# A change to a kernel

A Trainium2 kernel in Tile. Each change is traced through the code before it is run; then its result is given, and at the end why.

## The inputs

From the reference program:

~~~python
D_MODEL = 1024
BATCH = 1
SEQ = 2048
DEPTH = 1
D_MIX = D_MODEL
D_REC = D_MIX // 2
D_ATT = D_MIX - D_REC
N_LRU_BLOCKS = 8
LRU_BLOCK = D_REC // N_LRU_BLOCKS
LRU_C = 8.0
CONV_WIDTH = 4
HEAD_DIM = 64
N_HEADS = D_ATT // HEAD_DIM
DILATED_PATTERNS = ((128, 1), (512, 4), (2048, 16))
ROPE_THETA = 10000.0
NORM_EPS = 1e-6
NEG_INF = -1e30
D_IN_PROJ = 2 * D_REC + 4 * D_ATT
SPLIT_IDX = (D_REC, 2 * D_REC, 2 * D_REC + D_ATT, 2 * D_REC + 2 * D_ATT, 2 * D_REC + 3 * D_ATT)
DEPTH_2 = 2
GRID_W = 64
CTX_LEN = 256
BRANCH = 256
MIX_WIDTH = 4 * BRANCH
CONV_K = 3
ATT_HEADS = 4
ATT_KV_HEADS = 2
Q_BLOCK = 128
HG_HEADS = 4
HG_DK = BRANCH // HG_HEADS
HG_DV = BRANCH // HG_HEADS
HG_CHUNK = 64
FN_GROUPS = 4
FN_DIM = BRANCH // FN_GROUPS
EPS = 1e-6
IN_SPLITS = (256, 256, 256, 256,
             256, 128, 128, 256,
             256, 256, 256, 256, 256,
             256, 256)
IN_COLS = 3584
_drawn_inputs = setup_inputs
def setup_inputs(seed=0):
    out = dict(first_inputs(seed))
    for name, value in second_inputs(seed + 1).items():
        if name != "x":
            out[name + "_2"] = value
    return out
def setup_inputs(seed=0):
    import zlib
    import numpy as np
    out = dict(_drawn_inputs(seed))
    spreads = {}
    factors = {'conv_b': 3.954,
     'b_rg_a': 30.417,
     'b_rg_x': 8.0,
     'ctx_2': 8.0,
     'c_ctx_2': 8.0,
     'b_mod_2': 2.754,
     'q_norm_g_2': 8.0,
     'k_norm_g_2': 8.0,
     'hgrn_lb_2': 6.21,
     'hgrn_norm_g_2': 4.027}
    for name, (base, spread) in spreads.items():
        noise = np.random.default_rng([zlib.crc32(name.encode()), seed]).standard_normal(out[name].shape)
        drawn = base * np.exp(spread * noise) if base else spread * noise
        out[name] = __import__('jax').numpy.asarray(drawn.astype(out[name].dtype))
    for name, factor in factors.items():
        out[name] = (out[name] * factor).astype(out[name].dtype)
    return out
~~~

## The kernel

This version passes the check below. Parts that the changes do not touch are left out, as marked.

~~~python
from contextlib import ExitStack
import numpy as np
import concourse.bass as bass
import concourse.tile as tile
from concourse import mybir
F32 = mybir.dt.float32
F32R = mybir.dt.float32r
BF16 = mybir.dt.bfloat16
I32 = mybir.dt.int32
AF = mybir.ActivationFunctionType
ALU = mybir.AluOpType
AX = mybir.AxisListType
PSUM = bass.MemoryType.PSUM
DRAM = bass.MemoryType.DRAM
S = 2048
D = 1024
CT = 256
T2 = S + CT
KD = D // 128
# ... lines 20 to 27 left out
def two_parts(x):
    x = np.asarray(x, np.float64)
    hi = rnd12(x.astype(np.float32))
    lo = rnd12((x - hi).astype(np.float32))
    return np.stack([hi, lo])
def constants():
# ... lines 34 to 43 left out
    for d in range(2):
# ... lines 45 to 47 left out
        for m in (8, 16):
            t = i.reshape(-1, 2, m)[:, later].reshape(-1)[None]
            row.append((s_ // (2 * m) == t // (2 * m)) & ((s_ // m) % 2 == 1 - later))
        ms.append(np.concatenate(row, 1))
# ... lines 52 to 80 left out
    for s, sc in enumerate((1 / np.sqrt(S * 64.0), 1 / np.sqrt(CT * 64.0))):
        for q, m in enumerate((np.cos(a), np.sin(a))):
# ... lines 83 to 86 left out
def cols(a):
# ... lines 88 to 91 left out
PARAMS = [
    ("b_ada", 24), ("norm_pre", 8), ("norm_post", 8), ("conv_b", 4), ("b_rg_a", 4), ("b_rg_x", 4), ("lam", 4),
# ... lines 94 to 102 left out
NPAR = _at
def lay_out(x, c, positions, w_ada, b_ada, norm_pre, norm_post, w_in, conv_w, conv_b, w_rg_a, b_rg_a, w_rg_x, b_rg_x,
# ... lines 105 to 110 left out
    a["c1"] = np.ascontiguousarray(c.reshape(KD, 128).T)[:, :, None].copy()
    a["c2"] = np.ascontiguousarray(np.stack([c_2.reshape(KD, 128).T, c_ctx_2.reshape(KD, 128).T], 2))
    a["w_ada"] = np.ascontiguousarray(w_ada[0])
# ... lines 114 to 131 left out
    for nm, v in (
        ("b_ada", b_ada), ("norm_pre", norm_pre), ("norm_post", norm_post), ("conv_b", conv_b), ("b_rg_a", b_rg_a),
# ... lines 134 to 141 left out
    ):
        p[:, PAT[nm]] = cols(v)
    a["par"] = p
    return a
class Env:
    pass
def pcopy(nc, out, in_):
    nc.gpsimd.tensor_scalar(out=out, in0=in_, scalar1=1.0, scalar2=0.0, op0=ALU.mult, op1=ALU.add)
def split(env, hi, lo, src, hi_eng="act", lo_eng="dve"):
    nc = env.nc
    if hi_eng == "act":
        nc.scalar.copy(hi, src)
    elif hi_eng == "pool":
        pcopy(nc, hi, src)
    else:
        nc.vector.tensor_copy(hi, src)
    e = nc.gpsimd if lo_eng == "pool" else nc.vector
    e.tensor_tensor(out=lo, in0=src, in1=hi.bitcast(F32), op=ALU.subtract)
def over_tokens(env, out, r, n, rows=128):
    ni = n // 128
    for i in range(ni):
        env.nc.tensor.matmul(out[:, i * 128:(i + 1) * 128], r[:, i:i + 1].to_broadcast([128, rows]), env.ident, start=(i == 0), stop=(i == ni - 1))
def token_cols(env, pool, pp, sq, n, width, heads=1, bufs=1, out=None, tag="st"):
    nc = env.nc
    ni = n // 128
    w = ni * heads
    ind = env.ones[:, 0:1] if heads == 1 else env.blockones
    ps = pp.tile([128, 512], F32, tag=tag, name="ss_ps", bufs=bufs)
    for i in range(ni):
        nc.tensor.matmul(ps[:, i * heads:(i + 1) * heads], sq[:, i * 128:(i + 1) * 128], ind, start=(i == 0), stop=(i == ni - 1))
    a, r, t = (pool.tile([128, 8], F32, tag="tr_" + x, name="tr_" + x, bufs=2)[:, :w] for x in "art")
    if out is not None:
        r = out
    nc.vector.tensor_scalar(out=a, in0=ps[:, :w], scalar1=1.0 / width, scalar2=EPS, op0=ALU.mult, op1=ALU.add)
    nc.vector.tensor_scalar(out=r.bitcast(I32), in0=a.bitcast(I32), scalar1=-0.5, scalar2=float(0x5F3759DF), op0=ALU.mult, op1=ALU.add)
    for _ in range(4):
        nc.vector.scalar_tensor_tensor(out=t, in0=r, scalar=-0.5, in1=r, op0=ALU.mult, op1=ALU.mult)
        nc.vector.tensor_tensor(out=t, in0=t, in1=a, op=ALU.mult)
        nc.vector.scalar_tensor_tensor(out=r, in0=t, scalar=1.5, in1=r, op0=ALU.add, op1=ALU.mult)
    return r
def token_rstd(env, pool, pp, sq, n, width, heads=1, bufs=1, spread=("tr_e", 1), tags=("st", "st")):
    nc = env.nc
    ni = n // 128
    w = ni * heads
    r = token_cols(env, pool, pp, sq, n, width, heads, bufs, tag=tags[0])
    out = pp.tile([128, 512], F32, tag=tags[1], name="rs_ps", bufs=bufs)
    if heads == 1:
        over_tokens(env, out, r, n)
    else:
        e = pool.tile([128, 512], F32, tag=spread[0], name="tr_e", bufs=spread[1])[:, :n]
        nc.vector.tensor_copy(e.rearrange("p (w c) -> p w c", c=64), r.unsqueeze(2).to_broadcast([128, w, 64]))
        for i in range(ni):
            c = slice(i * 128, i * 128 + 128)
            nc.tensor.matmul(out[:, c], e[:, c], env.ident, start=(i == 0), stop=(i == ni - 1))
    return out[:, :n]
# ... lines 197 to 201 left out
    r = pool.tile([128, 16], F32, tag="ts_r", name="ts_r", bufs=2)[:, :ni]
    nc.vector.reciprocal(r, ps[:, :ni])
    return r
def squares(env, pool, xs, n):
    nc = env.nc
    a = pool.tile([128, 2, n], F32, tag="nsa", name="nsa", bufs=1)
    nc.scalar.activation(a, xs[:, 0:2], AF.Square)
    for k in range(2, KD, 2):
        b = pool.tile([128, 2, n], F32, tag="nsb", name="nsb", bufs=2)
        nc.scalar.activation(b, xs[:, k:k + 2], AF.Square)
        nc.gpsimd.tensor_tensor(out=a, in0=a, in1=b, op=ALU.add)
    nc.gpsimd.tensor_tensor(out=a[:, 0], in0=a[:, 0], in1=a[:, 1], op=ALU.add)
    return a[:, 0]
class Squares:
    def __init__(self, env, pool, n):
        self.env, self.pool, self.n, self.sum = env, pool, n, None
    def add(self, x):
        nc = self.env.nc
        if self.sum is None:
            self.sum = self.pool.tile([128, 512], F32, tag="sqs", name="sqs", bufs=2)[:, :self.n]
            nc.scalar.activation(self.sum, x, AF.Square)
        else:
            q = self.pool.tile([128, 512], F32, tag="sq", name="sq", bufs=2)[:, :self.n]
            nc.scalar.activation(q, x, AF.Square)
            nc.gpsimd.tensor_tensor(out=self.sum, in0=self.sum, in1=q, op=ALU.add)
def build_h(env, pool, pp, blocks, between=None):
    nc = env.nc
    todo = None
    for src, n, gb, hi, lo in blocks + [(None, 256, None, None, None)]:
        for t in range(0, n, 256):
            c = slice(t, t + 256)
            ready = None
            if src is not None:
                x = pool.tile([128, KD, 256], F32, tag="nx", name="nx", bufs=3)
                nc.sync.dma_start(out=x, in_=src[:, c].rearrange("(k p) t -> p k t", p=128))
                ready = (x, token_rstd(env, pool, pp, squares(env, pool, x, 256), 256, D, bufs=2), c, gb, hi, lo)
# ... lines 238 to 240 left out
            if todo:
                x_, r_, c_, (gain, bias), hi_, lo_ = todo
                for k in range(KD):
                    nc.vector.scalar_tensor_tensor(out=x_[:, k], in0=x_[:, k], scalar=gain[:, k:k + 1], in1=r_, op0=ALU.mult, op1=ALU.mult)
                    nc.scalar.activation(hi_[:, k, c_], x_[:, k], AF.Identity, bias=bias[:, k:k + 1])
                    nc.vector.scalar_tensor_tensor(out=lo_[:, k, c_], in0=x_[:, k], scalar=bias[:, k:k + 1], in1=hi_[:, k, c_].bitcast(F32), op0=ALU.add, op1=ALU.subtract)
            todo = ready
def build_known(env, alloc, pp, blocks):
    nc = env.nc
    for src, n, (gain, bias), hi, lo, cols in blocks:
        r = pp.tile([128, 512], F32, tag="rs", name="rs_ps", bufs=1)[:, :n]
        with env.tc.high_priority():
            over_tokens(env, r, cols, n)
        for k0 in range(0, KD, 4):
            x = alloc([128, 4, 512])[:, :, :n]
            nc.sync.dma_start(out=x, in_=src[k0 * 128:(k0 + 4) * 128].rearrange("(k p) t -> p k t", p=128))
            for i in range(4):
                k = k0 + i
                nc.vector.scalar_tensor_tensor(out=x[:, i], in0=x[:, i], scalar=gain[:, k:k + 1], in1=r, op0=ALU.mult, op1=ALU.mult)
                nc.scalar.activation(hi[:, k], x[:, i], AF.Identity, bias=bias[:, k:k + 1])
                nc.vector.scalar_tensor_tensor(out=lo[:, k], in0=x[:, i], scalar=bias[:, k:k + 1], in1=hi[:, k].bitcast(F32), op0=ALU.add, op1=ALU.subtract)
def weights(env, pool, w, slots, raw_pool=None, lo_eng="pool"):
# ... lines 263 to 265 left out
    hi = pool.tile([128, KD, 128], F32R, tag="whi", name="whi", bufs=slots)
    lo = pool.tile([128, KD, 128], F32R, tag="wlo", name="wlo", bufs=slots)
    split(env, hi, lo, t, hi_eng="act", lo_eng=lo_eng)
    return hi, lo
def product(env, ps, w, h):
    nc = env.nc
    whi, wlo = w
    hi, lo = h
    for k in range(KD):
        nc.tensor.matmul(ps, whi[:, k], hi(k), start=(k == 0), stop=False)
        nc.tensor.matmul(ps, whi[:, k], lo(k), start=False, stop=False)
        nc.tensor.matmul(ps, wlo[:, k], hi(k), start=False, stop=(k == KD - 1))
def products(env, pss, ws, h):
    nc = env.nc
    hi, lo = h
    for k0 in range(0, KD, KD // 2):
        for ps, (whi, wlo) in zip(pss, ws):
            for k in range(k0, k0 + KD // 2):
# ... lines 284 to 290 stand in the diff
    nc.sync.dma_start(out=cs, in_=cvec)
    sg = pool.tile([128, KD, nv], F32, tag="mod_s", name="mod_s", bufs=2)
    nc.scalar.activation(sg, cs, AF.Sigmoid)
    cz = pool.tile([128, KD, 6, 12], F32, tag="mod_z", name="mod_z", bufs=1)
    nc.vector.memset(cz, 0.0)
    for j in range(J):
        nc.vector.tensor_tensor(out=cz[:, :, j, j * nv:(j + 1) * nv], in0=cs, in1=sg, op=ALU.mult)
# ... lines 298 to 304 stand in the diff
    nc.vector.tensor_copy(row, ps[:J * nv])
    pt = pp.tile([128, 512], F32, tag="mod", name="mod_t", bufs=1)
    m = J * nv
    for i in range(4):
        nc.tensor.transpose(pt[:, i * m:(i + 1) * m], row[:, i * 128:(i + 1) * 128], env.ident[:m, :m])
    c = slice(e0 // 128, e1 // 128)
    nc.vector.tensor_tensor(out=out[:, c].rearrange("p (j i) v -> p i j v", i=4), in0=pt[:, :4 * m].rearrange("p (i j v) -> p i j v", i=4, v=nv),
                            in1=bias[:, c].rearrange("p (j i) -> p i j", i=4).unsqueeze(3).to_broadcast([128, 4, J, nv]), op=ALU.add)
    return out
def gain_bias(env, mod, v, norm, name):
    nc = env.nc
    g = env.const.tile([128, KD], F32, name=name)
    nc.vector.scalar_tensor_tensor(out=g, in0=mod[:, 8:16, v], scalar=1.0, in1=norm, op0=ALU.add, op1=ALU.mult)
    return g, mod[:, 0:8, v], mod[:, 16:24, v]
def silu_of(env, out, ps, tmp):
    env.nc.scalar.activation(tmp, ps, AF.Sigmoid)
    env.nc.vector.tensor_tensor(out=out, in0=tmp, in1=ps, op=ALU.mult)
# ... lines 322 to 344 left out
def rope_angles(env, pool, pos, inv, sgn, cos_dst, sin_dst):
    nc = env.nc
    for t in range(0, S, 512):
# ... lines 348 to 356 left out
        rest = 2 * np.pi
        for bits in (9, 9, 9, 24):
            e = np.floor(np.log2(rest))
            q = 2.0 ** (e - bits + 1)
            part = np.floor(rest / q) * q
            rest -= part
# ... lines 363 to 369 left out
        nc.scalar.activation(n, n, AF.Sin, scale=-1.0, bias=env.halfpi)
        nc.sync.dma_start(out=cos_dst[:, c], in_=n)
def in_proj_1(env, io, scr, mod):
    nc, tc = env.nc, env.tc
    par = env.par
    with ExitStack() as st:
        side = lambda x, n, **kw: st.enter_context(tc.tile_pool(name=n, bufs=1, side=x, reuse_waits="tile", **kw))
# ... lines 377 to 379 left out
        hi = [p.tile([128, KD, 512], F32R, name=f"h_hi{b}") for b, p in enumerate(big)]
        lo = [p.tile([128, KD, 512], F32R, name=f"h_lo{b}") for b, p in enumerate(big)]
        gb = []
        cur = {}
        def mm(w, n, tag="lin", bufs=3):
            ps = pl.tile([128, 512], F32, tag=tag, name="lin_ps", bufs=bufs)
            b = n // 512
            product(env, ps, w, (lambda k: hi[b][:, k], lambda k: lo[b][:, k]))
# ... lines 388 to 414 left out
        V = lambda p: (16 + p, v_tile, (p,))
        G = lambda p: (20 + p, gate_tile, (scr["g1"][p],))
        Q = lambda p: (8 + p, rope_tile, (scr["q1"][p], 0.125))
        K = lambda p: (12 + p, rope_tile, (scr["k1"][p], 1.0))
        def tiles_(*es):
            ws = [weights(env, wp, io["w_in"][e], 3) for e, _, _ in es]
            for n in range(0, S, 512):
                for w, (_, how, args) in zip(ws, es):
                    how(mm(w, n), n, *args)
        with tc.tile_pool(name="i1_k0", bufs=1, side="right", reuse_waits="tile") as wk0, \
                tc.tile_pool(name="i1_n", bufs=1, side="right", reuse_waits="tile") as np_, \
# ... lines 426 to 432 stand in the diff
            tiles_(V(0), G(0), V(1))
        with tc.tile_pool(name="i1_r", bufs=1, side="right", reuse_waits="tile") as rt:
            iv = rt.tile([128, 2], F32, name="iv")
            nc.sync.dma_start(out=iv[:, 0:1], in_=io["invfreq"])
            nc.sync.dma_start(out=iv[:, 1:2], in_=io["sgn"])
            rope_angles(env, rt, io["pos"], iv[:, 0:1], iv[:, 1:2], scr["cos1"], scr["sin1"])
        lp = side("right", "i1_l")
        HS = S // 2
        T = lambda n: lp.tile([128, HS], F32, tag="lru_" + n, name="lru_" + n, bufs=1)
        wga = lp.tile([128, 4, 128], F32, name="wga")
        wgx = lp.tile([128, 4, 128], F32, name="wgx")
        nc.sync.dma_start(out=wga, in_=io["w_rg_a"])
        nc.sync.dma_start(out=wgx, in_=io["w_rg_x"])
        ls = lru_constant(env, par["lam"])
        cw = par["conv_w"]
        with tc.tile_pool(name="i1_k", bufs=1, side="right", reuse_waits="tile") as wk:
            cur.update(wk=wk, bufs=3)
            for x, places in (("cos1", ("xc", "r")), ("sin1", ("i", "g"))):
                cur[x] = [T(t) for t in places]
                for half, t in enumerate(cur[x]):
# ... lines 453 to 460 left out
        def lru(c):
# ... lines 462 to 466 left out
            for half in range(0, S, HS):
                xc, r, i, g = T("xc"), T("r"), T("i"), T("g")
                for n in range(half, half + HS, 512):
# ... lines 470 to 479 left out
                    nc.vector.tensor_scalar(out=x, in0=xa[:, 3:], scalar1=cw[:, 12 + c:13 + c], scalar2=par["conv_b"][:, c:c + 1], op0=ALU.mult, op1=ALU.add)
                    for j in (2, 1, 0):
                        nc.vector.scalar_tensor_tensor(out=x, in0=xa[:, j:j + 512], scalar=cw[:, 4 * j + c:4 * j + c + 1], in1=x, op0=ALU.mult, op1=ALU.add)
                    for wt, dst, b in ((wga, r, "b_rg_a"), (wgx, i, "b_rg_x")):
                        pg = pl.tile([128, 512], F32, tag="gate", name="gate_ps", bufs=2)
                        nc.tensor.matmul(pg, wt[:, c], x, start=True, stop=True)
                        nc.scalar.activation(dst[:, cc], pg, AF.Sigmoid, bias=par[b][:, c:c + 1])
# ... lines 487 to 505 left out
def att_1(env, io, scr):
    nc, tc = env.nc, env.tc
    with ExitStack() as st:
        side = lambda x, n, **kw: st.enter_context(tc.tile_pool(name=n, bufs=1, side=x, reuse_waits="tile", **kw))
# ... lines 510 to 514 left out
        pp = side("left", "a1_p", space=PSUM)
# ... lines 516 to 534 left out
        def prepare(p, hh, made):
# ... lines 536 to 538 left out
            for t in range(0, S, 512):
                c = slice(t, t + 512)
                raws = []
                for src in (scr["q1"][p], scr["k1"][p]):
# ... lines 543 to 545 left out
                    raws.append(raw)
# ... lines 547 to 552 left out
                yield
            mx = T("mx", 48, pool=ap, bufs=2)
            banks = [(0, [(r, toks(16, r, 0, 128), toks(16, r, 0, 128)) for r in range(r0, r0 + 4)]) for r0 in range(0, 16, 4)]
            for pi, (d, R, B) in list(enumerate(PATTERNS))[1:]:
                cells = [(16 * pi + b * R + r, toks(d, r, b, 128), toks(d, r, b - 1 if b else 0, 256 if b else 128)) for b in range(B) for r in range(R)]
                banks += [(pi, cells[k:k + 2]) for k in range(0, 16, 2)]
            for pi, cells in banks:
# ... lines 560 to 562 left out
                for k, (slot, q, ks) in enumerate(cells):
# ... lines 564 to 567 left out
                firsts = [k for k, x in enumerate(cells) if len(range(*x[2].indices(S))) < w]
# ... lines 569 to 574 left out
                yield
# ... lines 576 to 592 left out
            yield
        def head(p, hh, vhl, qs, kh, kl, qm):
            acc = T("acc")
            oa = T("oa")
            def group(items, out_ps, pi, first, last):
                ps = pp.tile([128, 512], F32, tag="s", name="s_ps", bufs=3)
                tot = sum(it_[3] for it_ in items)
                nc.tensor.matmul(ps[:, :tot], idb, mk[:, :tot] if pi else env.mk_own[:, :tot], start=True, stop=False)
                at = 0
                for slot, kc, qc, n, _ in items:
# ... lines 603 to 605 left out
                P = T("P", 512, bufs=3)
# ... lines 607 to 611 left out
                for slot, kc, qc, n, oc in items:
                    v = vhl[pi][:, slot, hh]
                    nc.tensor.matmul(out_ps[:, oc], v, Ph[:, at:at + n], start=first and at == 0, stop=False)
                    nc.tensor.matmul(out_ps[:, oc], v, Pl[:, at:at + n], start=False, stop=last and at + n == tot)
# ... lines 616 to 620 left out
            def bank():
                return pp.tile([128, 512], F32, tag="o", name="o_ps", bufs=2)
            for r0 in range(0, 16, 4):
# ... lines 624 to 626 left out
                yield 0
            for r in range(4):
# ... lines 629 to 631 left out
                yield 1
# ... lines 633 to 635 left out
                yield 1
            for i in range(4):
# ... lines 638 to 641 left out
                yield 2
                g2 = [it(b0 + 1, 256), it(b0 + 3, 128)]
                if i:
                    g2.append((b0 - 1, toks(1, 0, b0 - 1, 128), toks(1, 0, b0, 128), 128, slice(0, 128)))
# ... lines 646 to 648 left out
                yield 2
            rec = sums_recip(env, pool, pm.tile([128, 512], F32, tag="mx", name="den_ps", bufs=2), acc, S)
            for n in range(0, S, 512):
                c = slice(n, n + 512)
                pd = pp.tile([128, 512], F32, tag="o", name="rec_ps", bufs=2)[:64]
                over_tokens(env, pd, rec[:, n // 128:n // 128 + 4], 512, 64)
# ... lines 655 to 662 left out
        env.mk_own = ap.tile([128, 512], BF16, name="mk_own")
        for i in range(4):
            nc.vector.tensor_copy(env.mk_own[:, i * 128:(i + 1) * 128], mk32[:, 0:128])
        def values(p, vhl):
            for d, R, B in PATTERNS:
# ... lines 668 to 678 left out
                vhl.append(vt)
                yield
        made, vhl = [], []
        vals = values(0, vhl)
        for _ in prepare(0, 0, made):
            pass
        for _ in vals:
            pass
        for k in range(8):
            p, hh = divmod(k, 2)
            now, vnow = made, vhl
            made = []
            ahead = prepare(*divmod(k + 1, 2), made) if k < 7 else iter(())
            if hh and p < 3:
                vhl = []
                vals = values(p + 1, vhl)
                next(vals)
            before = 0
            for pi in head(p, hh, vnow, *now):
                for _ in range(AHEAD):
                    next(ahead, None)
                if hh and pi != before:
                    next(vals, None)
                    before = pi
            for _ in ahead:
                pass
AHEAD = 3
def out_proj(env, name, w, y, blocks, groups, gain, epilogue):
    nc, tc = env.nc, env.tc
    with ExitStack() as st:
        side = lambda x, n, **kw: st.enter_context(tc.tile_pool(name=name + n, bufs=1, side=x, reuse_waits="tile", **kw))
        xp = side("right", "x")
        yp = side("right", "y")
        pool = side("right", "k")
        wp = side("right", "w")
# ... lines 714 to 721 stand in the diff
                for k in range(k0, k1):
                    x = xp.tile([128, 512], F32, tag="ox", name="ox", bufs=8)[:, :n]
                    nc.sync.dma_start(out=x, in_=y[k][:, t0:t0 + n])
# ... lines 725 to 752 stand in the diff
    ctx_all = l == 0
    with ExitStack() as st:
        side = lambda x, n, **kw: st.enter_context(tc.tile_pool(name=f"i2{l}_{n}", bufs=1, side=x, reuse_waits="tile", **kw))
        big = [side("left", "b0")]
        nx = [side("left", "n")]
        big += [side("left", f"b{b}") for b in range(1, 5)]
        n2 = side("left", "n2")
        nx0 = nx[0]
        nx.append(n2)
        def large(sh, place=None):
            nx.reverse()
            return (place or nx[1]).tile(sh, F32, tag="nx", name="nx", bufs=1)
# ... lines 765 to 767 left out
        npp = side("right", "np", space=PSUM)
        pl = side("left", "pl", space=PSUM)
        W = io["w_in_2"][l]
        NB = [(0, 512), (512, 512), (1024, 512), (1536, 512), (2048, 256)]
        hi, lo = [], []
        for p, (t, n) in zip(big, NB):
            hi.append(p.tile([128, KD, n], F32R, name=f"h2_hi{t}"))
            lo.append(p.tile([128, KD, n], F32R, name=f"h2_lo{t}"))
        gb = [gain_bias(env, mod, v, par[f"norm_g{l}"], f"gain2{l}{v}") for v in range(2)]
        order = (0, 1, 2, 4, 3)
        build_known(env, large, npp, [(h_src[b], n, gb[t0 // S][:2], hi[b], lo[b], stats[b]) for b, (t0, n) in [(b, NB[b]) for b in order]])
        made = [0, 0]
        def mm(w, t0, n):
            made[0] += 1
            if made[0] <= 15:
                return product_in(npp.tile([128, 512], F32, tag="st", name="lin0_ps", bufs=2), w, t0, n)
            return product_in(pl.tile([128, 512], F32, tag="lin", name="lin_ps", bufs=5), w, t0, n)
        def product_in(ps, w, t0, n):
            b = t0 // 512
            product(env, ps[:, :n], w, (lambda k: hi[b][:, k], lambda k: lo[b][:, k]))
# ... lines 788 to 792 left out
        def plain(dst, ps, t0, n, func=None):
# ... lines 794 to 801 left out
        def tiles_(*es):
            ws = [get(e) for e, _, _ in es]
            for b in order:
                for w, (e, dst, how) in zip(ws, es):
                    if ctx_all or b < 4 or e in (HI, HI + 1, AV, AK):
                        how(dst, mm(w, *NB[b]), *NB[b])
        def conv(p):
            nb = NB[:5 if ctx_all else 4]
# ... lines 810 to 821 left out
            cw = par[f"conv_w{l}"]
# ... lines 823 to 836 left out
        nc.vector.tensor_scalar(out=qg[:, 0:1], in0=par[f"qk_g{l}"][:, 0:1], scalar1=0.125, scalar2=None, op0=ALU.mult)
        nc.vector.tensor_scalar(out=qg[:, 1:2], in0=par[f"qk_s{l}"][:, 0:1], scalar1=0.125, scalar2=None, op0=ALU.mult)
        nc.vector.tensor_copy(qg[:, 2:3], par[f"qk_g{l}"][:, 1:2])
        nc.vector.tensor_copy(qg[:, 3:4], par[f"qk_s{l}"][:, 1:2])
        def normed_rope(dst, ps, t0, n):
# ... lines 842 to 848 left out
            r = token_rstd(env, n2, npp, r, n, 64, heads=2, bufs=2, spread=("nsb", 2))
# ... lines 850 to 861 left out
        def by_token(dst, ps, t0, n):
            v, vt = (wk.tile([128, 512], F32, tag="ev", name="ev", bufs=4)[:, :n] for _ in range(2))
            nc.scalar.copy(v, ps[:, :n])
            pt = npp.tile([128, 512], F32, tag="st", name="v_tp", bufs=2)
# ... lines 866 to 869 left out
        def recurrence(p):
# ... lines 871 to 874 left out
            for t0, n in NB:
# ... lines 876 to 933 left out
        hi_of = lambda p: scr["hi"][:, p * 128:(p + 1) * 128]
# ... lines 935 to 947 left out
def att_2(env, io, scr, l):
    nc, tc = env.nc, env.tc
    par = env.par
    NK = T2 // 128
    NB = [(0, 512), (512, 512), (1024, 512), (1536, 512), (2048, 256)]
    with ExitStack() as st:
        pool, pool2 = (st.enter_context(tc.tile_pool(name=f"a2{l}{x}", bufs=1, side="left", reuse_waits="tile")) for x in "ab")
        pp = st.enter_context(tc.tile_pool(name=f"a2{l}_p", bufs=1, space=PSUM, side="left", reuse_waits="tile"))
# ... lines 956 to 966 left out
        def keys(g):
            own, oth = slice(g * 64, g * 64 + 64), slice(64 - g * 64, 128 - g * 64)
            khs = []
            for b, (t0, n) in enumerate(NB):
# ... lines 971 to 975 left out
                khs.append(kh)
            return khs
        def low_keys(g, khs):
            own = slice(g * 64, g * 64 + 64)
            ks = []
            for b, (t0, n) in enumerate(NB):
# ... lines 982 to 986 left out
                ks.append((khs[b], kl))
# ... lines 988 to 995 left out
        def maxima(qs, qm, khs, t0, n):
            k0 = 0 if t0 < S else S
            chunks = [(k, min(512, T2 - k)) for k in range(k0, T2, 512)]
# ... lines 999 to 1001 left out
            for i in range(ni):
                for j, pair in enumerate(pairs):
                    pss = []
                    for k, kn in pair:
                        ps = pp.tile([128, 512], F32, tag="st", name="mx_ps", bufs=2)
                        nc.tensor.matmul(ps[:, :kn], qs[:, i * 128:(i + 1) * 128], khs[k // 512][:, :kn], start=True, stop=True)
                        pss.append(ps)
                    if len(pair) == 2:
                        a = T("mxa", bufs=2)
                        nc.scalar.copy(a, pss[0])
                        nc.vector.tensor_tensor_scan(out=a, data0=a, data1=pss[1], initial=NEG, op0=ALU.max, op1=ALU.max)
                        nc.vector.tensor_copy(mx[:, i, j:j + 1], a[:, 511:512])
                    else:
                        nc.vector.tensor_reduce(out=mx[:, i, j:j + 1], in_=pss[0][:, :kn], op=ALU.max, axis=AX.X)
# ... lines 1016 to 1022 left out
            pt = pp.tile([128, 512], F32, tag="st", name="mt_ps", bufs=2)
# ... lines 1024 to 1026 left out
        def head(g, hh, qs, qm, keys, t0, n):
            kt0 = 0 if t0 < S else S // 128
            acc = T("acc", bufs=2)
            po = pp.tile([128, 512], F32, tag="o", name="o_ps", bufs=1)
            for kt in range(kt0, NK):
                kh, kl = (x[:, kt % 4 * 128:kt % 4 * 128 + 128] for x in keys[kt // 4])
                ps = pp.tile([128, 512], F32, tag="s", name="s_ps", bufs=2)
                nc.tensor.matmul(ps[:, :n], kh, qs[:, :n], start=True, stop=False)
                nc.tensor.matmul(ps[:, :n], kl, qm[:, :n], start=False, stop=True)
                P = T("P", bufs=3)
# ... lines 1037 to 1043 left out
                nc.tensor.matmul(po[:, :n], vhl[:, kt, g], Ph[:, :n], start=(kt == kt0), stop=False)
                nc.tensor.matmul(po[:, :n], vhl[:, kt, g], Pl[:, :n], start=False, stop=(kt == NK - 1))
            rec = sums_recip(env, pool, pp.tile([128, 512], F32, tag="st", name="den_ps", bufs=2), acc, n)
            pd = pp.tile([128, 512], F32, tag="st", name="rec_ps", bufs=2)[:64, :n]
            over_tokens(env, pd, rec, n, 64)
            ol, gt = (T(x, bufs=b, rows=64)[:, :n] for x, b in (("ol", 2), ("gt", 1)))
            nc.scalar.copy(ol, po[64:128, :n])
            nc.sync.dma_start(out=gt, in_=scr["az"][g][hh * 64:hh * 64 + 64, t0:t0 + n])
            nc.vector.tensor_tensor(out=ol, in0=ol, in1=po[0:64, :n], op=ALU.add)
            nc.vector.tensor_tensor(out=ol, in0=ol, in1=pd, op=ALU.mult)
            nc.gpsimd.tensor_tensor(out=ol, in0=ol, in1=gt, op=ALU.mult)
            nc.sync.dma_start(out=scr["y2"][2 + g][hh * 64:hh * 64 + 64, t0:t0 + n], in_=ol)
# ... lines 1056 to 1062 stand in the diff
                    qs, qm = queries(hh, q, n)
                    maxima(qs, qm, khs, t0, n)
                    ks = ks or low_keys(g, khs)
                    vhl = vhl or values()
                    if todo:
                        head(*todo)
                        yield
                    todo = (g, hh, qs, qm, ks, t0, n)
        head(*todo)
def hgrn_bounds(env, lbp):
    nc = env.nc
    t = lambda n: env.const.tile([128, 2, 2], F32, name="lb_" + n)
    x = lbp.rearrange("p (d l a) -> p d l a", d=2, l=2)
    m, e0, e1, z, p0, p1 = t("m"), t("e0"), t("e1"), t("z"), t("p0"), t("p1")
    nc.vector.tensor_tensor(out=m, in0=x[:, :, 0], in1=x[:, :, 1], op=ALU.max)
    nc.vector.tensor_tensor(out=e0, in0=x[:, :, 0], in1=m, op=ALU.subtract)
    nc.vector.tensor_tensor(out=e1, in0=x[:, :, 1], in1=m, op=ALU.subtract)
    nc.scalar.activation(e0, e0, AF.Exp)
    nc.scalar.activation(e1, e1, AF.Exp)
    nc.vector.tensor_tensor(out=z, in0=e0, in1=e1, op=ALU.add)
    nc.vector.reciprocal(z, z)
    nc.vector.tensor_tensor(out=p0, in0=e0, in1=z, op=ALU.mult)
    nc.vector.tensor_tensor(out=p1, in0=e1, in1=z, op=ALU.mult)
# ... lines 1086 to 1092 left out
def hgrn(env, io, scr, l):
    nc, tc = env.nc, env.tc
    par = env.par
    segs = [(S // 128, CT // 128, l == 0), (0, S // 128, True)]
    with ExitStack() as st_:
# ... lines 1098 to 1103 left out
        for b in list(range(S // 128, T2 // 128)) + list(range(S // 128)):
            nc.sync.dma_start(out=vts[b], in_=scr["hi"][b * 128:(b + 1) * 128])
        seen = set()
        by = lambda x, j: x.rearrange("p (g j) -> p g j", j=j)
# ... lines 1108 to 1110 left out
        def direction(d):
            E, L = (0, 1) if d == 0 else (1, 0)
            P = lambda sh, name, pool=(own, other)[d]: pool.tile(sh, F32, name=f"{name}{d}")
            st = P([128, 2, 128], "st", pool)
            nc.vector.memset(st, 0.0)
# ... lines 1116 to 1118 left out
            blocks = []
            for c0, n, wo in segs:
                bl = [(c0 + c, min(4, n - c), wo) for c in range(0, n, 4)]
                blocks += bl if d == 0 else bl[::-1]
            def bank(i, *sh):
                return psp.tile([128, 512], F32, tag=f"l{i % 2}", name="l_ps", bufs=1)
            def near(Kt, n):
                for j, (c, a) in enumerate((c, a) for c in range(n) for a in range(2)):
# ... lines 1127 to 1165 left out
            for c0, n, wo in blocks:
# ... lines 1167 to 1172 left out
                K = get("K", scr["hK"])
# ... lines 1174 to 1180 left out
                for m in (4, 8, 16, 32, 64):
# ... lines 1182 to 1192 left out
                    pn = pool.tile([128, 1024 // (2 * m)], F32, tag=f"p{2 * m}_{d}", name=f"p{2 * m}", bufs=1)[:, :g]
                    mul(pn, pv[:, :, 0], pv[:, :, 1])
                    pm = pn
                chain = lambda name: psp.tile([128, 512], F32, tag="st", name=name, bufs=1)
                for j in (range(0, n, 2) if d == 0 else range(n - 2, -1, -2)):
                    pair = [(c, a) for c in (j, j + 1) for a in range(2)]
                    pt = chain("kt_ps")
                    for i, (c, a) in enumerate(pair):
# ... lines 1201 to 1204 left out
                    for i, (c, a) in enumerate(pair):
# ... lines 1206 to 1211 left out
                    for c in ((j, j + 1) if d == 0 else (j + 1, j)):
                        if wo:
                            for a in range(2):
                                oc = slice((c - j) * 256 + a * 128, (c - j) * 256 + a * 128 + 128)
                                nc.tensor.matmul(po[:, oc], st[:, a], Q[:, c, a], start=True, stop=False)
                                for h in range(2):
                                    nc.tensor.matmul(po[rows[h], oc], vts[c0 + c][:, a * 128 + h * 64:a * 128 + h * 64 + 64],
                                                     at[:, c, a, h], start=False, stop=True)
                        for a in range(2):
                            nc.vector.scalar_tensor_tensor(out=st[:, a], in0=st[:, a], scalar=pm[:, 2 * c + a:2 * c + a + 1],
# ... lines 1222 to 1230 left out
                yield
        for _ in zip(direction(0), direction(1)):
            yield
        for i, t0 in enumerate(range(0, T2 if l == 0 else S, 256)):
            fs = (first, other)[i % 2].tile([128, 2, 512], F32, tag=f"K{i % 2}", name="fs", bufs=1)
            sq, r = fs[:, 0], fs[:, 1]
# ... lines 1237 to 1240 left out
            nc.scalar.activation(by_a(sq), o, AF.Square)
            rs = token_rstd(env, pool, psp, sq, 512, 64, heads=2, tags=("st", f"l{i % 2}"))
            for a in range(2):
                x = r[:, a * 256:a * 256 + 256]
                nc.vector.scalar_tensor_tensor(out=x, in0=x, scalar=par[f"hg_g{l}"][:, a:a + 1], in1=rs[:, a * 256:a * 256 + 256], op0=ALU.mult, op1=ALU.mult)
# ... lines 1246 to 1248 left out
            if t0 % 1024 == 768:
                yield
def fourier(env, io, scr, l):
    nc, tc = env.nc, env.tc
    with ExitStack() as st:
        pool = st.enter_context(tc.tile_pool(name=f"fo{l}", bufs=1, side="right", reuse_waits="tile"))
        pp = st.enter_context(tc.tile_pool(name=f"fo{l}_p", bufs=1, space=PSUM, side="right", reuse_waits="tile"))
# ... lines 1256 to 1264 left out
        for a in range(2):
# ... lines 1266 to 1284 left out
            folds.append(fo)
        ps = pp.tile([128, 512], F32, tag="z", name="mid_ps", bufs=1)
# ... lines 1287 to 1289 left out
        ys = [pool.tile([128, S], F32, tag="u", name="y", bufs=2) for _ in range(2)]
        for par_, pair in enumerate(((2, 0), (3, 1))):
            sines = []
            for q in pair:
                tab = []
                for h in range(2):
                    tb = pool.tile([128, 4, 512], F32R, tag="tab", name="tab", bufs=3)
                    nc.gpsimd.dma_start(out=tb, in_=io["dft"][h, :, q])
                    tab.append(tb)
                zh = pool.tile([128, 4, 256], F32R, tag="zh", name="zh", bufs=2)
                zl = pool.tile([128, 4, 256], F32R, tag="zl", name="zl", bufs=2)
                for nt in range(0, 4, 2):
                    ps = pp.tile([128, 512], F32, tag="z", name="z_ps", bufs=1)
# ... lines 1303 to 1309 left out
                for a in range(2):
                    ac = slice(a * 128, a * 128 + 128)
                    ps = pp.tile([128, 512], F32, tag="r", name="r_ps", bufs=1)
# ... lines 1313 to 1319 left out
                    if q >= 2:
                        qs = pool.tile([128, 512], F32, tag="qs", name="qs", bufs=3)
                        nc.scalar.copy(qs, ps)
                        sines.append(qs)
# ... lines 1324 to 1326 left out
                    if par_ == 0:
                        V(out=y[:, 2046:1024:-2], in0=ps[:, 1:], in1=qs[:, 1:], op=ALU.add)
                        pm = pp.tile([128, 512], F32, tag="pm", name="pm_ps", bufs=1)
# ... lines 1330 to 1337 left out
                yield
# ... lines 1339 to 1345 left out
        if l == 0:
            tabs = []
            for h in range(2):
                tb = pool.tile([128, 4, 512], F32R, tag="tab", name="tabc", bufs=3).rearrange("p (q i) (j c) -> p q (i j) c", q=2, j=2)
                nc.gpsimd.dma_start(out=tb[:, :, 0:2], in_=io["dft_c"][h])
                tabs.append(tb)
# ... lines 1352 to 1354 left out
            for a in range(2):
                u = pool.tile([128, CT], F32, tag="zg", name="uc", bufs=2)
                nc.sync.dma_start(out=u, in_=scr["fu"][a][:, S:T2])
                us.append(u)
            for q in range(2):
                ps = pp.tile([128, 512], F32, tag="z", name="zc_ps", bufs=1)
# ... lines 1361 to 1367 left out
            for a in range(2):
                ac = slice(a * 128, a * 128 + 128)
                ps = pp.tile([128, 512], F32, tag="z", name="yc_ps", bufs=1)
                steps = [(x, y_, q, nt) for q in range(2) for nt in range(2) for x, y_ in ((ch, 0), (ch, 1), (cl, 0))]
                for i, (x, y_, q, nt) in enumerate(steps):
# ... lines 1373 to 1377 left out
def mixed(first, others, steps):
    rest = (x for o in others for x in o)
    due = 0
    for _ in first:
        due += steps
        while due >= 1:
            next(rest, None)
            due -= 1
    for _ in rest:
        pass
RATE = (1, 1)
def build(tc, io, out):
    nc = tc.nc
    env = Env()
    env.nc, env.tc = nc, tc
    with ExitStack() as st:
        env.const = st.enter_context(tc.tile_pool(name="const", bufs=1))
        dram = st.enter_context(tc.tile_pool(name="scratch", bufs=1, space=DRAM))
        K = lambda n, sh, dt=F32: env.const.tile(sh, dt, name=n)
        env.ident = K("ident", [128, 128])
        nc.sync.dma_start(out=env.ident, in_=io["ident"])
        env.blockones = K("blockones", [128, 2])
        nc.sync.dma_start(out=env.blockones, in_=io["blockones"])
        env.ones = K("ones", [128, 2])
        nc.vector.memset(env.ones, 1.0)
        env.eps = K("eps", [128, 1])
        nc.vector.memset(env.eps, EPS)
        env.halfpi = K("halfpi", [128, 1])
        nc.vector.memset(env.halfpi, float(np.pi / 2))
        par = K("par", [128, NPAR])
        nc.sync.dma_start(out=par, in_=io["par"])
        env.par = {n: par[:, sl] for n, sl in PAT.items()}
        scr = {}
        X = lambda n, sh, dt=F32: dram.tile(sh, dt, name=n)
        for nm, cnt, sh in (("y1", 8, [128, S]), ("q1", 4, [128, S]), ("k1", 4, [128, S]), ("g1", 4, [128, S]), ("m1", 8, [3, S])):
            scr[nm] = [X(f"{nm}_{i}", sh) for i in range(cnt)]
        scr["v1"] = X("v1", [S, 512])
        scr["n1"] = [X(f"n1_{i}", [2, S]) for i in range(8)]
        h1 = [X(f"h1_{b}", [D, 512]) for b in range(S // 512)]
# ... lines 1417 to 1420 left out
        with tc.tile_pool(name="mod_p", bufs=1, space=PSUM, side="right", reuse_waits="tile") as mpp:
            att_1(env, io, scr)
            with tc.tile_pool(name="mod", bufs=1, side="right", reuse_waits="tile") as mp:
                modulation(env, mp, mpp, io["w_ada"], io["c1"], env.par["b_ada"], 1, mod1, 2 * D)
                for l in range(2):
                    modulation(env, mp, mpp, io["w_mod_2"][l], io["c2"], env.par[f"b_mod{l}"], 2, mod2[l])
        stats = [[K(f"stats{l}{b}", [128, 4 if b < 4 else 2]) for b in range(5)] for l in range(2)]
        with tc.tile_pool(name="cs", bufs=1, side="right", reuse_waits="tile") as cp, \
                tc.tile_pool(name="cs_p", bufs=1, space=PSUM, side="right", reuse_waits="tile") as cpp:
            x = cp.tile([128, KD, CT], F32, name="ctx")
            nc.sync.dma_start(out=x, in_=io["ctxT"].rearrange("(k p) t -> p k t", p=128))
            token_cols(env, cp, cpp, squares(env, cp, x, CT), CT, D, out=stats[0][4])
        gp = K("gp", [128, KD])
        nc.vector.tensor_tensor(out=gp, in0=mod1[:, 16:24, 0], in1=env.par["norm_post"], op=ALU.mult)
# ... lines 1435 to 1446 stand in the diff
                nc.sync.dma_start(out=x, in_=io["xT"][e * 128:(e + 1) * 128, c])
                nc.vector.scalar_tensor_tensor(out=m, in0=m, scalar=gp[:, e:e + 1], in1=r, op0=ALU.mult, op1=ALU.mult)
                nc.vector.tensor_tensor(out=x, in0=x, in1=m, op=ALU.add)
                sqh.add(x)
                nc.sync.dma_start(out=h1[t0 // 512][e * 128:(e + 1) * 128], in_=x)
            token_cols(env, pool, pp, sqh.sum, n, D, out=stats[0][t0 // 512])
        out_proj(env, "o1", io["w_out"], scr["y1"], [(t, 512, None) for t in range(0, S, 512)], [(0, 4), (4, 8)], env.par["norm_ra"], epi1)
        env.lb = hgrn_bounds(env, env.par["hgrn_lb"])
        src = h1 + [io["ctxT"]]
        for l in range(2):
            sc = {}
            for nm, cnt, sh in (("y2", 8, [128, T2]), ("hK", 2, [128, T2 // 128, 2, 128]), ("hQ", 2, [128, T2 // 128, 2, 128]),
                                ("hKt", 2, [128, T2 // 128, 2, 128]), ("hU", 2, [128, T2 // 128, 2, 128]), ("hp", 2, [128, T2 // 128, 2, 32]), ("hz", 2, [128, T2]), ("fu", 2, [128, T2]), ("fz", 2, [128, T2]), ("az", 2, [128, T2]), ("aq", 2, [128, T2])):
                sc[nm] = [X(f"{nm}_{l}{i}", sh) for i in range(cnt)]
            for nm, sh in (("ak", [128, T2]), ("av", [T2, 128]), ("hi", [T2, 256])):
                sc[nm] = X(f"{nm}_{l}", sh)
            mod = mod2[l]
            in_proj_2(env, io, sc, l, mod, src, stats[l])
            mixed(att_2(env, io, sc, l), [hgrn(env, io, sc, l), fourier(env, io, sc, l)], RATE[l])
            blocks = [(t, 512, 0) for t in range(0, S, 512)] + ([(S, CT, 1)] if l == 0 else [])
            nxt = [X(f"h2_{l}{t}", [D, n]) for t, n, _ in blocks]
# ... lines 1468 to 1474 stand in the diff
                        nc.sync.dma_start(out=x, in_=src[t0 // 512][rows])
                        nc.vector.scalar_tensor_tensor(out=x, in0=ps, scalar=mod[:, 16 + e, v:v + 1], in1=x, op0=ALU.mult, op1=ALU.add)
                        sq.add(x)
                        if l == 0:
# ... lines 1479 to 1484 stand in the diff
                    r = token_rstd(env, pool, pp, sq.sum, n, D)
                    for e, x in enumerate(hs):
                        nc.vector.scalar_tensor_tensor(out=x, in0=x, scalar=env.par["final_g"][:, e:e + 1], in1=r, op0=ALU.mult, op1=ALU.mult)
                        nc.sync.dma_start(out=out[e * 128:(e + 1) * 128, c], in_=x)
            out_proj(env, f"o2{l}", io["w_out_2"][l], sc["y2"], blocks, None, None, epi2)
            src = nxt
def kernel(**inputs):
    import concourse.bacc as bacc
    from concourse.bass_utils import run_bass_kernel_spmd
    arrays = lay_out(**{k: np.asarray(v) for k, v in inputs.items()})
    arrays.update(constants())
    nc = bacc.Bacc("TRN2", target_bir_lowering=False, num_devices=1)
    io = {k: nc.dram_tensor("in_" + k, v.shape, mybir.dt.from_np(v.dtype), kind="ExternalInput").ap() for k, v in arrays.items()}
    out = nc.dram_tensor("out", (D, S), F32, kind="ExternalOutput").ap()
# ... lines 1499 to 1502 left out
~~~

## The check

Each version is built for the chip and then run in the instruction-level simulator with its race detector on. The run must end, and the outputs must be finite and agree with the reference within bounds. A version can fail by a data race, a semaphore race, a deadlock, NaN or inf, wrong values, a read of memory that it has not written, or a refusal by the build. The simulator fills memory that was never written with NaN and refuses most reads of bytes that still belong to an earlier tile. Tile gives a tile its slot at its first write; tiles of one tag take their slots in the order in which the code first writes them, while other ready work may be reordered; a deadlock over slots is found when the kernel is built.

## Change 1, to the kernel above

~~~diff
--- before.py
+++ after.py
@@ -284,7 +284,7 @@
                 nc.tensor.matmul(ps, whi[:, k], hi(k), start=(k == 0), stop=False)
                 nc.tensor.matmul(ps, whi[:, k], lo(k), start=False, stop=False)
                 nc.tensor.matmul(ps, wlo[:, k], hi(k), start=False, stop=(k == KD - 1))
-def modulation(env, pool, pp, w, cvec, bias, nv, out, e0=0, e1=3 * D):
+def modulation(env, pool, pp, w, cvec, bias, nv, out, e0=0, e1=3 * D, ahead=5):
     nc = env.nc
     J = (e1 - e0) // 512
     cs = pool.tile([128, KD, nv], F32, tag="mod_c", name="mod_c", bufs=2)
@@ -298,7 +298,7 @@
     ps = pp.tile([128, 512], F32, tag="mod", name="mod_ps", bufs=1)
     for j in range(J):
         for k in range(KD):
-            wt = pool.tile([128, 512], F32, tag="modw", name="modw", bufs=3)
+            wt = pool.tile([128, 512], F32, tag="modw", name="modw", bufs=ahead)
             nc.sync.dma_start(out=wt, in_=w[k * 128:(k + 1) * 128, e0 + j * 512:e0 + (j + 1) * 512])
             nc.tensor.matmul(ps[:J * nv], cz[:, k, j, :J * nv], wt, start=(j == 0 and k == 0), stop=(j == J - 1 and k == KD - 1))
     row = pool.tile([12, 512], F32, tag="modr", name="modr", bufs=1)[:J * nv]
@@ -426,7 +426,7 @@
                 tc.tile_pool(name="i1_m", bufs=1, side="right", reuse_waits="tile") as mp, \
                 tc.tile_pool(name="i1_np", bufs=1, space=PSUM, side="right", reuse_waits="tile") as npp:
             def modulate():
-                modulation(env, mp, npp, io["w_ada"], io["c1"], par["b_ada"], 1, mod, 0, 2 * D)
+                modulation(env, mp, npp, io["w_ada"], io["c1"], par["b_ada"], 1, mod, 0, 2 * D, ahead=3)
                 gb.extend(gain_bias(env, mod, 0, par["norm_pre"], "gain1")[:2])
             build_h(env, np_, npp, [(io["xT"][:, b * 512:(b + 1) * 512], 512, gb, hi[b], lo[b]) for b in range(S // 512)], modulate)
             cur.update(wk=wk0, bufs=2)
@@ -714,8 +714,8 @@
         pp = side("left", "p", space=PSUM)
         sp = side("left", "s", space=PSUM)
         ws = [weights(env, wp, w[e], KD, lo_eng=("dve", "pool")[e % 2]) for e in range(KD)]
-        def prepare(t0, n):
-            his, los = [], []
+        def prepare(t0, n, his, los):
+            gs = []
             for k0, k1 in groups or [(0, KD)]:
                 xs = []
                 sq = Squares(env, pool, n)
@@ -725,28 +725,50 @@
                     if groups:
                         sq.add(x)
                     xs.append(x)
+                gs.append((k0, k1, xs, groups and token_cols(env, pool, sp, sq.sum, n, 512)))
+            yield
+            for k0, k1, xs, cols in gs:
                 if groups:
-                    r = token_rstd(env, pool, sp, sq.sum, n, 512)
-                for k in range(k0, k1):
+                    r = sp.tile([128, 512], F32, tag="st", name="rs_ps", bufs=1)[:, :n]
+                    over_tokens(env, r, cols, n)
+                for k, x in zip(range(k0, k1), xs):
                     hi, lo = (yp.tile([128, 512], F32R, tag=t, name=t, bufs=11 if groups else 12)[:, :n] for t in ("ohi", "olo"))
-                    x = xs[k - k0]
                     if groups:
                         nc.vector.scalar_tensor_tensor(out=x, in0=x, scalar=gain[:, k:k + 1], in1=r, op0=ALU.mult, op1=ALU.mult)
                     split(env, hi, lo, x)
                     his.append(hi)
                     los.append(lo)
-            return his, los
-        todo = None
-        for blk in blocks + [None]:
-            ready = prepare(*blk[:2]) if blk else None
-            if todo:
-                (t0, n, extra), (his, los) = todo
-                def prods(es, his=his, los=los, n=n):
-                    pss = [pp.tile([128, 512], F32, tag="lin", name="op_ps", bufs=4)[:, :n] for e in es]
-                    products(env, pss, [ws[e] for e in es], (lambda k: his[k], lambda k: los[k]))
-                    return zip(es, pss)
-                epilogue(pool, sp, t0, n, extra, prods)
-            todo = (blk, ready)
+            yield
+        rest = iter(())
+        ahead = None
+        for b, blk in enumerate(blocks):
+            if b == 0:
+                his, los = [], []
+                for _ in prepare(*blk[:2], his, los):
+                    pass
+            else:
+                his, los = ahead
+            t0, n, extra = blk
+            def prods(es, his=his, los=los, n=n):
+                pss = [pp.tile([128, 512], F32, tag="lin", name="op_ps", bufs=4)[:, :n] for e in es]
+                products(env, pss, [ws[e] for e in es], (lambda k: his[k], lambda k: los[k]))
+                return zip(es, pss)
+            nxt = iter(())
+            if b + 1 < len(blocks):
+                ahead = [], []
+                nxt = prepare(*blocks[b + 1][:2], *ahead)
+            next(nxt, None)
+            now = epilogue(pool, sp, t0, n, extra, prods)
+            next(now)
+            for _ in rest:
+                pass
+            next(now)
+            next(nxt, None)
+            next(now)
+            rest = now
+        for _ in rest:
+            pass
+COLUMNS = (range(0, 2), range(2, 6), range(6, 8))
 def in_proj_2(env, io, scr, l, mod, h_src, stats):
     nc, tc = env.nc, env.tc
     par = env.par
@@ -1056,7 +1078,7 @@
         todo = vhl = None
         for g in range(2):
             khs, ks = keys(g), None
-            for t0, n in ([] if l else NB[4:] * (1 - g)) + NB[:4] + ([] if l else NB[4:] * g):
+            for t0, n in (NB[b] for b in ((0, 1, 4, 2, 3), (0, 1, 2, 3, 4))[g] if l == 0 or b < 4):
                 q = T("nq", bufs=2)[:, :n]
                 nc.sync.dma_start(out=q, in_=scr["aq"][g][:, t0:t0 + n])
                 for hh in range(2):
@@ -1435,12 +1457,13 @@
         def epi1(pool, pp, t0, n, extra, prods):
             c = slice(t0, t0 + n)
             mix, sq, sqh = [], Squares(env, pool, n), Squares(env, pool, n)
-            for es in (range(0, 4), range(4, 8)):
+            for es in COLUMNS:
                 for e, ps in prods(es):
-                    m = pool.tile([128, 512], F32, tag="mix", name="mix", bufs=9)
+                    m = pool.tile([128, 512], F32, tag="mix", name="mix", bufs=10)
                     nc.scalar.copy(m, ps)
                     sq.add(m)
                     mix.append(m)
+                yield
             r = token_rstd(env, pool, pp, sq.sum, n, D)
             for e, m in enumerate(mix):
                 x = pool.tile([128, 512], F32, tag="ex", name="ex", bufs=4)
@@ -1468,7 +1491,7 @@
             def epi2(pool, pp, t0, n, v, prods):
                 c = slice(t0 - S * v, t0 - S * v + n)
                 hs, sq = [], Squares(env, pool, n)
-                for es in (range(0, 4), range(4, 8)):
+                for es in COLUMNS:
                     for e, ps in prods(es):
                         x = pool.tile([128, 512], F32, tag="ex", name="ex", bufs=5 if l == 0 else 12)[:, :n]
                         rows = slice(e * 128, (e + 1) * 128)
@@ -1479,6 +1502,7 @@
                             nc.sync.dma_start(out=nxt[t0 // 512][rows], in_=x)
                         else:
                             hs.append(x)
+                    yield
                 if l == 0:
                     token_cols(env, pool, pp, sq.sum, n, D, out=stats[1][t0 // 512])
                 else:
~~~

### Trace

1. The diff, hunk by hunk.
   - `modulation` gains `ahead=5`. Tag `modw` goes from 3 to 5 slots of 2 KiB per partition, and the call inside `in_proj_1` keeps 3.
   - `out_proj.prepare` becomes a generator with two yields. Phase one loads `ox` tiles and runs `token_cols`; phase two runs `over_tokens` into tag `st` and splits into `ohi`/`olo`.
   - The block loop interleaves phase one of block b+1, the column groups of block b, and the tail of block b-1 (`rest`).
   - `COLUMNS` is 2, 4 and 2 output tiles.
   - `att_2` changes the order of its query blocks.
   - `epi1` and `epi2` become generators. Tag `mix` goes from 9 to 10 slots.

2. `modulation`: `wt` is written by a DMA and read by one matmul, in a five-slot rotation. The matmuls still run in j, k order, with `start` only at j = k = 0 and `stop` only at the last one. This adds 4 KiB per partition, in a scope that follows `att_1`. The total of the open pools cannot be formed from the printed lines. Nothing else moves here.

3. Generator protocol. `epi1` yields three times, once per entry of `COLUMNS`, and the loop calls `next(now)` three times, so no StopIteration escapes. The tail runs either through `rest` in the next block or in the last `for _ in rest`. `prepare` yields twice: block 0 is exhausted by a `for`, and later blocks get two `next(nxt, None)` calls. At the second yield `his` and `los` are filled. `prods` binds `his`, `los` and `n` as defaults, so a later block does not alter an earlier closure. At the last block `nxt` is an empty iterator and the default absorbs it.

4. `att_2` order. For l = 0 and g = 0 the blocks are 0, 1, 4, 2, 3; for g = 1 they are 0 to 4. For l = 1 the filter `b < 4` drops block 4. Each block appears once per g, and the `[g]` index is evaluated when the generator is built. The `todo` tuple carries its own `t0, n`. Same work in another order.

5. `ox` and `ohi` counts in o1. Phase one of block 1 needs 8 `ox` slots of 8, and block 0's x tiles were consumed by its splits. Phase two of block 1 wants 8 `ohi` while block 0's 8 are read by columns 6 to 8. With 11 slots, three are free and the fourth waits for those products. The products need `lin` banks (4) that are emptied by copies into `mix`, and none of that depends on the new `ohi`. Ready work may pass the waiting split, so this closes.

6. `mix`, 10 slots: block 0 holds 8 until its tail, block 1 writes 2 in columns 0 to 2, and then the tail frees the 8. Exactly 10 suffice, provided the tail can run.

7. `sqs`, 2 slots, at b = 1. Block 0's `sq.sum` holds one from its columns to its tail. The two sums of `prepare(2)` use the other in turn, each released by its `ss_ps` matmuls. Block 1's `sq.sum` then takes it. The tail of block 0 reads its own sum, frees that slot, and `sqh.sum` takes it. This closes on the same proviso.

8. What of the `tr_r` tiles, which now live across a yield? `token_cols` makes them with `bufs=2`, and the returned `r` is kept in `gs` as `cols`. In o1, groups are (0, 4) and (4, 8), so each `prepare` holds two. Writes in code order:
   - b = 0: `prepare(0)` writes #1 and #2, and its phase two reads both. `prepare(1)` phase one writes #3 and #4. Columns 0 to 2 and 2 to 6 of block 0 write no `tr_r`, and `rest` is empty. Phase two of `prepare(1)` reads #3 and #4 in `over_tokens`. Both slots come free.
   - b = 1: `next(nxt, None)` runs phase one of `prepare(2)`, which writes #5 and #6. Then `next(now)` runs columns 0 to 2 of block 1. Then `for _ in rest: pass` runs the tail of `epi1` for block 0, where `r = token_rstd(env, pool, pp, sq.sum, n, D)` calls `token_cols` with `out` None and writes #7.
   - Only after that does `next(nxt, None)` run phase two of `prepare(2)`, whose `over_tokens(env, r, cols, n)` are the last reads of #5 and #6.

9. Is the epilogue's pool another one? The call is `epilogue(pool, sp, t0, n, extra, prods)`, and `prepare` uses `token_cols(env, pool, sp, ...)`. Same SBUF pool, same tag, two slots. So #7 needs the slot of #5 or #6.

10. Can the scheduler bring the later `over_tokens` forward to release #5? Its target is `sp.tile(..., tag="st", name="rs_ps", bufs=1)`. The tail's `token_rstd` uses `sp` with the default tags ("st", "st") and `bufs=1`. First writes of `st` in code order at b = 1: `ss_ps` for #5, `ss_ps` for #6, `ss_ps` for #7, `rs_ps` of the tail, `ss_ps` for the `sqh` statistics, then `rs_ps` for #5 and `rs_ps` for #6. Tiles of one tag are first written in that order.
    - `rs_ps` for #5 must follow the tail's `rs_ps`.
    - The tail's `rs_ps` is written by matmuls that read #7.
    - #7 cannot be written until #5 or #6 is released.
    - #5 is released only after the matmuls into its `rs_ps`, and #6 comes later still.

    The cycle is closed, and reordering of ready work does not break it. The `st` bank itself adds a second block: there is only one slot.

11. Could the tail's #7 be a tile that is never written? In `token_cols` `r` is replaced only if `out is not None`. The `sqh` call passes `out`, so it takes no `tr_r`; `token_rstd` passes none, so #7 is written by `out=r.bitcast(I32)`. The cycle stands.

12. The second projection: `groups` is None, so `prepare` makes no `tr_r` and no `st` tile, and `cols` is None and unused. For l = 1, `ex` has 12 slots against 8 held plus 2 new. No such cycle there.

13. Weighing. The `tr_r`/`st` cycle in o1 at b = 1 follows from fixed slot counts and first-write order, so it holds on every schedule, and slot deadlocks are found while the kernel is built. The space totals cannot be formed, but the growth is small. The forecast is a deadlock over slots at the build: two live `tr_r` tiles of the block ahead against the epilogue tail's third.

Verdict before the run: it deadlocks (chance of passing: 4 in 100).

### Result

The version deadlocked.

~~~text
DeadlockException: Deadlock detected!
Tile ex_11460 (needed by I-11461, InstDMACopy from kernel.py::1470) is waiting for a slot of tag 'ex' (without tag= or offset=, a tile's tag is its name) of pool 'o1k' (bufs=4); all of that tag's slots are held by ex_11429, ex_11436, ex_11444, ex_11452.
Tile ox_11744 (needed by I-11745, InstDMACopy from kernel.py::724) is waiting for a slot of tag 'ox' (without tag= or offset=, a tile's tag is its name) of pool 'o1x' (bufs=8); all of that tag's slots are held by ox_11261, ox_11265, ox_11270, ox_11275, ox_11302, ox_11306, ox_11311, ox_11316.
Tile tr_r_11408 (needed by I-11411, InstTensorScalarPtr from kernel.py::176) is waiting for a slot of tag 'tr_r' (without tag= or offset=, a tile's tag is its name) of pool 'o1k' (bufs=2); all of that tag's slots are held by tr_r_11286, tr_r_11327.
Tile mix_11614 (needed by I-11615, InstTensorCopy from kernel.py::1463) is waiting for a slot of tag 'mix' (without tag= or offset=, a tile's tag is its name) of pool 'o1k' (bufs=10); all of that tag's slots are held by mix_11022, mix_11026, mix_11131, mix_11136, mix_11141, mix_11146, mix_11251, mix_11256, mix_11393, mix_11397.
Tile op_ps_11684 (needed by I-11686, InstMatmult from kernel.py::284) is waiting for a slot of tag 'lin' of pool 'o1p' (bufs=4); all of that tag's slots are held by op_ps_11514, op_ps_11515, op_ps_11516, op_ps_11517.
If the tiles on a line above must be live at the same time, raise bufs= for their tag or give some of them another tag.
  line 1523, in kernel: with tile.TileContext(nc, schedule_with_timeline_sim=True) as tc:
~~~

## Trying a fix

Steps 8 to 10 found this fault: `tr_r_11408` is the tail's #7, and holders `tr_r_11286` and `tr_r_11327` are #5 and #6. The `ex`, `mix`, `lin` and `ox` waits follow from it. `prepare` needs its own tag for columns kept across the yield.

~~~diff
--- before.py
+++ after.py
@@ -726,5 +726,5 @@
                         sq.add(x)
                     xs.append(x)
-                gs.append((k0, k1, xs, groups and token_cols(env, pool, sp, sq.sum, n, 512)))
+                gs.append((k0, k1, xs, groups and token_cols(env, pool, sp, sq.sum, n, 512, out=pool.tile([128, 4], F32, tag="gcols", name="gcols", bufs=2)[:, :n // 128])))
             yield
             for k0, k1, xs, cols in gs:
~~~

Tag `gcols` holds the two kept results; phase two reads them before the next phase one writes. The tail alone then takes `tr_r`. Each earlier `st` tile is read and freed without the later `rs_ps`, so one bank suffices despite step 10's last sentence. The `sqs` and `mix` orders close with 2 and 10 slots. Two tiny slots join pool `o1k`; its unprinted space total and a hidden later fault remain the risks. Chance of passing: 87 in 100.

The patched version passed the check.

The patched version passed, so slot orders and space close with the two `gcols` slots added. The run does not show which hunk of the change would pass alone, nor which order the scheduler chose, and it was not on a chip. The patch cures the fault for the check: the kept columns no longer hold `tr_r`. It gives up no overlap and no part of the change. The try's statement that `prepare` needs its own tag is too strong: the message also offers a larger `bufs=`, and by the count of step 8 a third `tr_r` slot would break the cycle too, though that was not run.

## Why change 1 failed

The rule is Tile's slot and first-write order, as stated under the check: a tile waits until a slot of its tag is free, and tiles of one tag are first written in code order. Before the change, `token_rstd` in `prepare` read each `tr_r` in `over_tokens` before the code wrote the next. With `out` given, the `tr_r` tile of `token_cols` is never written and takes no slot.

On a chip. The build stops while the instructions are being ordered, so no program exists and nothing reaches a chip.

On a chip. The build stops while the instructions are being ordered, so no program exists and nothing reaches a chip.

The trace in hindsight. Steps 8 to 11 decided it, and they hold except for step 10's closing remark. That remark, that the single `st` slot adds a second block, is not borne out: the message lists no wait on `st`, the patched version passed with that one slot, and the first-write order of the tag closes the cycle whatever its slot count.

Step 6's count holds: the message lists ten `mix` holders, eight plus two, waiting behind the tail. Step 7's `sqs` count is consistent with the message, where that tag does not appear, and with the patched version's pass on two slots. The space totals left unformed in steps 2 and 13 fit: the patched version, which keeps that growth, was built and passed.

To carry over. When a tile is kept live over other code, as across a generator's yield, list in code order the tiles of its tag and pool that are first written before its last read, and compare those still live with the tag's slots. If one of them must wait, check whether anything keeps the read from moving forward; here it is the first-write order of the tag that the reading matmuls write.
